# A change to a kernel

A Trainium2 kernel in raw Bass. Each change is traced through the code before it is run; then its result is given, and at the end why.

## The inputs

From the reference program:

~~~python
D_MODEL = 1024
BATCH = 1
SEQ = 1024
DEPTH = 2
DEC_BATCH = 8
DEC_SEQ = 16
PAST_LEN = 2048
CHUNK = 64
HEAD_DIM = 64
ROPE_THETA = 10000.0
NORM_EPS = 1e-6
Q_BLOCK = 128
NEG_INF = -1e30
SCALE = HEAD_DIM ** -0.5
A_Q_HEADS = 8
A_KV_HEADS = 2
A_GROUP = A_Q_HEADS // A_KV_HEADS
WINDOW = 128
WINDOW_CHUNKS = WINDOW // CHUNK
B_HEADS = 4
C_HEADS = 16
FORGET_BIAS_CENTER = 4.0
D_FF = -(-(8 * D_MODEL) // (3 * 256)) * 256
N_EVEN = (DEPTH + 1) // 2
N_ODD = DEPTH // 2
A_Q_W = A_Q_HEADS * HEAD_DIM
A_KV_W = A_KV_HEADS * HEAD_DIM
B_QK_W = 2 * B_HEADS * HEAD_DIM
B_V_W = B_HEADS * 2 * HEAD_DIM
AB_IN = A_Q_W + 2 * A_KV_W + 2 * B_QK_W + B_V_W
AB_OUT = A_Q_W + B_V_W
AB_SPLITS = (A_Q_W, A_Q_W + A_KV_W, A_Q_W + 2 * A_KV_W, A_Q_W + 2 * A_KV_W + B_QK_W, A_Q_W + 2 * A_KV_W + 2 * B_QK_W)
C_W = C_HEADS * HEAD_DIM
C_IN = 3 * C_W + C_HEADS
kernel_name = 'hybrid_streaming_encoder_step'
_drawn_inputs = setup_inputs
def setup_inputs(seed: int = 0) -> dict:
    key = jax.random.key(seed)
    ks = jax.random.split(key, 20)
    def nrm(k, shape, scale=1.0):
        return jax.random.normal(k, shape, jnp.float32) * scale
    win = min(WINDOW, PAST_LEN)
    return {
        'x_prompt': nrm(ks[0], (BATCH, SEQ, D_MODEL)),
        'x_sample': nrm(ks[1], (DEC_BATCH, DEC_SEQ, D_MODEL)),
        'cache_a_k': nrm(ks[2], (N_EVEN, DEC_BATCH, win, A_KV_HEADS, HEAD_DIM)),
        'cache_a_v': nrm(ks[3], (N_EVEN, DEC_BATCH, win, A_KV_HEADS, HEAD_DIM)),
        'cache_b_k': nrm(ks[4], (N_EVEN, DEC_BATCH, PAST_LEN, 2 * B_HEADS, HEAD_DIM)),
        'cache_b_v': nrm(ks[5], (N_EVEN, DEC_BATCH, PAST_LEN, B_HEADS, 2 * HEAD_DIM)),
        'cache_c_k': nrm(ks[6], (N_ODD, DEC_BATCH, PAST_LEN, C_HEADS, HEAD_DIM)),
        'cache_c_v': nrm(ks[7], (N_ODD, DEC_BATCH, PAST_LEN, C_HEADS, HEAD_DIM)),
        'cache_c_logf': jax.nn.log_sigmoid(FORGET_BIAS_CENTER + nrm(ks[8], (N_ODD, DEC_BATCH, PAST_LEN, C_HEADS))),
        'norm_gains': 1.0 + nrm(ks[9], (DEPTH, 4, D_MODEL), 0.02),
        'w_ab_in': nrm(ks[10], (N_EVEN, D_MODEL, AB_IN), D_MODEL ** -0.5),
        'w_ab_out': nrm(ks[11], (N_EVEN, AB_OUT, D_MODEL), AB_OUT ** -0.5),
        'a_sinks': nrm(ks[12], (N_EVEN, A_Q_HEADS), 0.5),
        'b_lambda': nrm(ks[13], (N_EVEN, 4, HEAD_DIM), 0.1),
        'b_subln': 1.0 + nrm(ks[14], (N_EVEN, 2 * HEAD_DIM), 0.02),
        'w_c_in': nrm(ks[15], (N_ODD, D_MODEL, C_IN), D_MODEL ** -0.5),
        'c_forget_bias': FORGET_BIAS_CENTER + nrm(ks[16], (N_ODD, C_HEADS), 0.1),
        'w_c_out': nrm(ks[17], (N_ODD, C_W, D_MODEL), C_W ** -0.5),
        'w_ffn_in': nrm(ks[18], (DEPTH, D_MODEL, 2 * D_FF), D_MODEL ** -0.5),
        'w_ffn_out': nrm(ks[19], (DEPTH, D_FF, D_MODEL), D_FF ** -0.5),
    }
def setup_inputs(seed=0):
    import zlib
    import numpy as np
    out = dict(_drawn_inputs(seed))
    spreads = {}
    factors = {'a_sinks': 8.0, 'b_lambda': 3.737, 'b_subln': 2.94}
    for name, (base, spread) in spreads.items():
        noise = np.random.default_rng([zlib.crc32(name.encode()), seed]).standard_normal(out[name].shape)
        drawn = base * np.exp(spread * noise) if base else spread * noise
        out[name] = __import__('jax').numpy.asarray(drawn.astype(out[name].dtype))
    for name, factor in factors.items():
        out[name] = (out[name] * factor).astype(out[name].dtype)
    return out
~~~

## The kernel

This version passes the check below. Parts that the changes do not touch are left out, as marked.

~~~python
import math
from contextlib import ExitStack, contextmanager
import numpy as np
import concourse.bass as bass
from concourse import mybir
F32 = mybir.dt.float32
F32R = mybir.dt.float32r
BF16 = mybir.dt.bfloat16
ALU = mybir.AluOpType
ACT = mybir.ActivationFunctionType
AX = mybir.AxisListType
P = 128
D = 1024
KT = D // P
PROMPT = 1024
TILES_P = PROMPT // P
TILES = TILES_P + 1
TOKENS = TILES * P
STREAMS, FRAMES, PAST = 8, 16, 2048
DH = 64
# ... lines 21 to 25 left out
A_Q, A_KV, B_H, C_H = 8, 2, 4, 16
# ... lines 27 to 33 left out
def rows(ap, count=P):
    return bass.AP(ap.tensor, ap.offset, [[0, count]] + [list(x) for x in ap.ap[1:]])
class Stage:
# ... lines 37 to 39 left out
        self.before = self.nc.snapshot_sems()
# ... lines 41 to 45 left out
    def sb(self, name, shape, dtype=F32):
        return self.ctx.enter_context(self.nc.sbuf_tensor(f"{self.name}_{name}", shape, dtype))
    def ps(self, name, shape, dtype=F32):
        return self.ctx.enter_context(self.nc.psum_tensor(f"{self.name}_{name}", shape, dtype))
    def sem(self, name):
        return self.nc.alloc_semaphore(f"{self.name}_{name}")
# ... lines 52 to 64 left out
AB_PIECES = ((KA, 256), (QA, 512), (QB, 512), (KB, 512), (VB, 512))
# ... lines 66 to 68 left out
def project_ab(nc, name, x_tile, gain, w, tables, q_hi, q_lo, q_sample, v, k_rows_out, v_rows_out, direct):
# ... lines 70 to 78 left out
    with Stage(nc, name) as st:
        ht_hi, ht_lo = st.sb("ht_hi", [P, KT, TOKENS], F32R), st.sb("ht_lo", [P, KT, TOKENS], F32R)
        x, h = st.sb("x", [P, slots, D]), st.sb("h", [P, 2, D])
        squares, g = st.sb("squares", [P, D]), st.sb("g", [P, D])
        ident, minus_half = st.sb("ident", [P, P]), st.sb("minus_half", [P, 1])
# ... lines 84 to 135 left out
        def _(sp):
# ... lines 137 to 140 left out
            def load_w(c, k):
                first, n = AB_PIECES[c]
# ... lines 143 to 363 left out
C_PIECES = ((3 * D - 332, 348, "f"), (D, 512, "k"), (D + 512, 512, "k"), (2 * D, 344, "v"), (2 * D + 344, 348, "v"),
            (0, 512, "q"), (512, 512, "q"))
def project_c(nc, name, ht_hi, ht_lo, w, bias, cache, q_hi, q_lo, q_sample, v, k_out, v_out, logf_prompt, logf_sample, ck, neg_c):
# ... lines 367 to 369 left out
    for c, (first, n, kind) in enumerate(C_PIECES):
# ... lines 371 to 382 left out
    with Stage(nc, name) as st:
# ... lines 384 to 387 left out
        ident = st.sb("ident", [P, P])
# ... lines 389 to 398 left out
        (setup, whi_done, wlo_done, mm_done, z_done, turned_done, cols_done, colslo_done, whole_done) = (st.sem(n) for n in (
            "setup", "whi_done", "wlo_done", "mm_done", "z_done", "turned_done", "cols_done", "colslo_done", "whole_done"))
        (b_loaded, past_loaded, zero_done, f_done, low_done, soft_done, logf_done, past_turned, past_copied,
         prompt_turned, prompt_done, logf_stored, new_loaded, sample_done, decay_stored) = (st.sem(n) for n in (
# ... lines 403 to 410 left out
        def row_stores(s):
            c, kind, t = steps[s]
            first, n, _ = C_PIECES[c]
# ... lines 414 to 419 left out
        def col_stores(s):
            c, kind, r = steps[s]
            at, j = col_number[s] % 2, C_PIECES[c][0] // P
            hi, lo = cols_hi[:, at].bitcast(F32), cols_lo[:, at].bitcast(F32)
# ... lines 424 to 442 left out
        def _(sp):
            def load_w(c, k):
                first, n, _ = C_PIECES[c]
                if c:
                    sp.wait_ge(wlo_done, KT * (c - 1) + k + 1)
                sp.dma_start(raw[:, k, 0:n], w_v[:, k, first:first + n]).then_inc(raw_loaded[k], 16)
# ... lines 449 to 464 left out
            for s, (c, kind, r) in enumerate(steps):
# ... lines 466 to 486 left out
                if s == logf_at + 6:
                    sp.wait_ge(prompt_done, 5)
                    sp.dma_start(ck[:, 0], logf_p[:].bitcast(F32)).then_inc(decay_stored, 16)
                    sp.dma_start(ck[:, 1], sum_p[:]).then_inc(decay_stored, 16)
# ... lines 491 to 550 left out
        def _(dve):
# ... lines 552 to 576 left out
            for s, (c, kind, r) in enumerate(steps):
# ... lines 578 to 581 left out
                if kind == "f":
                    dve.wait_ge(z_done, s + 1)
                    dve.tensor_tensor(zf[:, r, :], z[:, s % 2, n_v:n_v + C_H], b[:], ALU.add).then_inc(f_done, 1)
# ... lines 585 to 597 left out
                if s == logf_at + 1:
# ... lines 599 to 602 left out
                    dve.tensor_tensor_scan(sum_p[:], logf_p[:].bitcast(F32), zeros[0:C_H, 0:PROMPT], 0.0, ALU.add,
                                           ALU.add).then_inc(prompt_done, 1)
# ... lines 605 to 611 left out
                if s == logf_at + 3:
                    dve.wait_ge(new_loaded, 16 * STREAMS)
                    dve.wait_ge(past_copied, 4)
                    dve.tensor_tensor_scan(sum_s[:], logf_s[:], zeros[:], 0.0, ALU.add, ALU.add).then_inc(sample_done, 1)
# ... lines 616 to 622 left out
        def _(pe):
            def multiply(s):
                c, kind, r = steps[s]
# ... lines 626 to 635 left out
                for k in range(KT):
                    if s == 0:
                        pe.wait_ge(wlo_done, k + 1)
                    for j in range(3):
                        a, m = ht_lo if j == 2 else ht_hi, w_lo if j == 1 else w_hi
                        flags = dict(start=(k == 0 and j == 0), stop=(k == KT - 1 and j == 2))
                        if kind == "q":
                            block_of, token = slice(r // 3 * P, (r // 3 + 1) * P), slice(r % 3 * gw, (r % 3 + 1) * gw)
# ... lines 644 to 656 left out
            for s in range(len(steps)):
# ... lines 658 to 667 left out
                    last.then_inc(past_turned, 1)
                if s == logf_at:
                    pe.wait_ge(logf_done, 1)
# ... lines 671 to 677 stand in the diff
    first = [max(0, t - 1) if window else 0 for t in range(TILES_P)]
    count = [t + 1 - first[t] for t in range(TILES_P)]
    order = list(range(0, TILES_P, 2)) + list(range(TILES_P - 1, 0, -2))
# ... lines 681 to 684 left out
    for t in order:
        mine = []
        for a in range(0, count[t], 4):
            mine.append((g, a, min(a + 4, count[t])))
            g += 1
        unit_groups.append(mine)
    groups = g
    assert groups % 2 == 0
    with Stage(nc, name) as st:
        q_hi, k_both = st.sb("q_hi", [P, 2, PROMPT], F32R), st.sb("k_both", [P, 2, PROMPT], F32R)
        if ck is None:
            q_lo = st.sb("q_lo", [P, 2, PROMPT], F32R)
        else:
            q_lo, k_hi = (st.sb(n, [DH + 2, 2, PROMPT], F32R) for n in ("q_lo", "k_hi"))
            ones = st.sb("ones", [DH + 2, PROMPT])
        v = st.sb("v", [P, 2, TILES_P, dv])
        probs = st.sb("probs", [P, 4, PROMPT])
        probs_t = st.sb("probs_t", [P, 4, TILES_P, P])
        out = st.sb("out", [P, 2, TILES_P, dv])
        ident = st.sb("ident", [P, P])
        ident_b = st.sb("ident_b", [P, P], BF16)
        mask = st.sb("mask", [P, 2 * P], BF16)
        top, neg_top = st.sb("top", [P, 4]), st.sb("neg_top", [P, 4])
        total, inv = st.sb("total", [P, 4]), st.sb("inv", [P, 4])
        scores = st.ps("scores", [P, 2, PROMPT])
        turned = st.ps("turned", [P, 2, 4, P])
        pv = st.ps("pv", [P, 2, 512])
        setup = st.sem("setup")
        qk_loaded, loaded, stored, copied = (st.sems(n, 2) for n in ("qk_loaded", "loaded", "stored", "copied"))
# ... lines 714 to 720 stand in the diff
            sink_exp = st.sb("sink_exp", [P, 4])
            neg_sink_done, sink_exp_done, total_done = (
                st.sem(n) for n in ("neg_sink_done", "sink_exp_done", "total_done"))
        if diff:
            lam = st.sb("lam", [P, 4, DH])
            lam_sum, lam_exp, neg_lam = st.sb("lam_sum", [P, 2]), st.sb("lam_exp", [P, 2]), st.sb("neg_lam", [P, 1])
            lam_loaded, lam_done, lam_exp_done = (st.sem(n) for n in ("lam_loaded", "lam_done", "lam_exp_done"))
        block = st.block()
        def ahead(step, i, j, more):
            if j < units:
                step(i, j)
            elif more:
                step(i + 1, j - units)
        @block.sync
        def _(sp):
# ... lines 736 to 754 stand in the diff
                if sinks is not None:
                    s_i = sinks[0:1, bass.ds(2 * i + e, 1)]
                    sp.dma_start(sink[:, e:e + 1], rows(s_i)).then_inc(loaded[e], 16)
            def store(i, e):
# ... lines 759 to 761 left out
                sp.dma_start(o[0:PROMPT, bass.ds(o_cols(i, e), dv)].rearrange("(t p) d -> p t d", p=P),
                             out[:, e]).then_inc(stored[e], 16)
            for q in stored:
                sp.nop().then_inc(q, 16)
# ... lines 766 to 769 left out
            for i in range(trips - 1):
# ... lines 771 to 776 left out
            for e in range(2):
                store(trips - 1, e)
            sp.wait_ge(stored[1], 16 * (trips + 1))
            if not diff:
                sp.wait_ge(stored[0], 16 * (trips + 1))
        @block.gpsimd
        def _(pool):
# ... lines 784 to 795 left out
            else:
                pool.nop().then_inc(setup, 1)
# ... lines 798 to 800 left out
            if ck is not None:
                pool.memset(ones[DH:DH + 2], 1.0).then_inc(setup, 1)
                for e in range(2):
                    pool.wait_ge(setup, 7 + e)
                    pool.tensor_copy(q_lo[DH:DH + 2, e], ones[DH:DH + 2]).then_inc(setup, 1)
            else:
                pool.nop().then_inc(setup, 3)
# ... lines 808 to 811 left out
        def _(pe):
            pe.nop().then_inc(pv_done, 4)
            pe.wait_ge(setup, 9)
            def score(i, j):
                e, r, t = place(j)
                n = units * i + j
                if r == 0:
                    pe.wait_ge(qk_loaded[e], 16 * n_qk_loads * (i + 1))
# ... lines 820 to 831 left out
            def turn(i, j):
# ... lines 833 to 835 left out
                for g, a, b in unit_groups[r]:
                    pe.wait_ge(copied[g % 2], (groups // 2) * (2 * i + e) + g // 2 + 1)
# ... lines 838 to 840 left out
            def attend(i, j):
                e, r, t = place(j)
                n = units * i + j
                for g, a, b in unit_groups[r]:
                    pe.wait_ge(copied[g % 2], 1 + (groups // 2) * (2 * i + e) + g // 2 + 1)
# ... lines 846 to 875 left out
        def _(act):
            act.nop().then_inc(exp_done, 2)
            act.nop().then_inc(copied[1], 1)
# ... lines 879 to 906 left out
        def _(dve):
            dve.nop().then_inc(copied[0], 1)
            dve.nop().then_inc(out_done, 2)
            dve.nop().then_inc(inv_done, 4)
            if diff:
                dve.wait_ge(lam_loaded, 16)
                for x in range(2):
                    dve.tensor_tensor_reduce(lam[:, 2 * x, :], lam[:, 2 * x, :], lam[:, 2 * x + 1, :], 1.0, 0.0,
                                             ALU.mult, ALU.add, lam_sum[:, x:x + 1]).then_inc(lam_done, 1)
                dve.wait_ge(lam_exp_done, 1)
                dve.tensor_scalar(neg_lam[:], lam_exp[:, 1:2], lam_exp[:, 0:1], -LAM_INIT, ALU.subtract,
                                  ALU.add).then_inc(lam_done, 1)
# ... lines 919 to 940 left out
            def output(i, j):
# ... lines 942 to 945 left out
                if sinks is not None:
                    dve.wait_ge(sink_exp_done, 4 + n + 1)
                    dve.tensor_tensor(total_j, total_j, sink_exp[:, j % 4:j % 4 + 1], ALU.add).then_inc(total_done, 1)
# ... lines 949 to 954 left out
                dst, src = out[:, e, t, :], pv[:, j % 2, 0:dv]
                if diff and e == 1:
# ... lines 957 to 960 left out
                    dve.tensor_tensor(dst, src, out[:, 0, t, :], ALU.add).then_inc(out_done, 1)
# ... lines 962 to 970 left out
            if sinks is not None:
                dve.nop().then_inc(sink_exp_done, 4)
            maximum(0, 0)
            maximum(0, 1)
            maximum(0, 2)
            copy_even(0, 0)
# ... lines 977 to 985 stand in the diff
    U = STREAMS * groups
    assert U == (2 * B_H if diff else C_H)
    width, bank = 4 * P, 512
# ... lines 989 to 992 left out
    pairs = 4 * groups
# ... lines 994 to 1012 left out
    seq, count, emptied = {}, {}, {"act": 0, "dve": 0}
    engine_of = {}
    def use(key, engine, ops=1):
        seq[key] = len(seq)
        emptied[engine] += ops
        count[key], engine_of[key] = emptied[engine], engine
# ... lines 1019 to 1028 left out
            if u < U and s == 7:
                use(("sk", u, 0), "act")
                use(("sk", u, 1), "act")
    use(("fin", 0), "dve")
# ... lines 1033 to 1042 stand in the diff
        ident, ident_b, mask = st.sb("ident", [P, P]), st.sb("ident_b", [P, P], BF16), st.sb("mask", [P, P], BF16)
        neg_top = st.sb("neg_top", [P, 4])
        total, inv = st.sb("total", [P, S]), st.sb("inv", [P, S])
        scores_a, scores_b = st.ps("scores_a", [P, bank]), st.ps("scores_b", [P, 2 * bank])
# ... lines 1047 to 1061 left out
        qk_loaded, v_loaded, stored = st.sems("qk_loaded", 2), st.sems("v_loaded", 2), st.sems("stored", 4)
        kc_loaded, vc_loaded = st.sems("kc_loaded", 2 * parts), st.sems("vc_loaded", parts)
        (setup, turn_done, act_emptied, dve_emptied, scores_done, neg_done, exp_done, pv_done, inv_done, o_copied, back_done, out_done, pt_done, pt_copied) = (
            st.sem(n) for n in ("setup", "turn_done", "act_emptied", "dve_emptied", "scores_done", "neg_done",
                                "exp_done", "pv_done", "inv_done", "o_copied", "back_done", "out_done", "pt_done", "pt_copied"))
        (q_loaded, new_loaded, vnew_loaded, q_done, kt_done, ktn_done, s_done, s_copied, s_max_done, s_neg_done, s_exp_done, s_total_done, s_inv_done, s_pv_done,
         scaled, ot_done, ot_copied, s_stored) = (st.sem(n) for n in (
             "q_loaded", "new_loaded", "vnew_loaded", "q_done", "kt_done", "ktn_done", "s_done", "s_copied", "s_max_done", "s_neg_done", "s_exp_done", "s_total_done",
# ... lines 1070 to 1076 stand in the diff
            neg_lam, odd, weight = st.sb("neg_lam", [P, 2]), st.sb("odd", [P, 1]), st.sb("weight", [P, 1])
            inv_lam = st.sb("inv_lam", [P, S])
            o_first_head = st.sb("o_first_head", [P, 4, FRAMES])
            lam_loaded, lam_done, lam_exp_done, inv_lam_done, o_half = (
                st.sem(n) for n in ("lam_loaded", "lam_done", "lam_exp_done", "inv_lam_done", "o_half"))
# ... lines 1082 to 1087 stand in the diff
        def scores_of(n):
            return scores_a[:] if n % 2 == 0 else scores_b[:]
        def stream_of(u):
            return u % STREAMS
        def columns_of(u):
            return slice(u // STREAMS * width, (u // STREAMS + 1) * width)
        def frames_of(u):
            return slice(stream_of(u) * FRAMES, (stream_of(u) + 1) * FRAMES)
        def last_use(n):
            return seq[("p", n, len(group_of_step[n % S]) - 1)]
        @block.sync
        def _(sp):
            def load_qk(h):
# ... lines 1101 to 1118 stand in the diff
                c = v_cols(2 * p)
                sp.dma_start(vp[:, p % 2], v[0:PROMPT, c:c + P].rearrange("(t p) d -> p t d", p=P)).then_inc(
                    v_loaded[p % 2], 16)
            def store(k):
# ... lines 1123 to 1125 left out
                both = slice(a, b + 1, b - a)
                sp.wait_ge(out_done, 2 * (k + 1))
                sp.dma_start(o[0:PROMPT, c:c + P].rearrange("(t p) d -> p t d", p=P)[:, both],
                             out[:, both]).then_inc(stored[j], 16)
            def load_keys(u):
                if u >= 2:
                    sp.wait_ge(s_done, 2 * (u - 1))
                for x in range(parts):
                    sp.dma_start(kc[:, u % 2, 1 + per * x:1 + per * (x + 1)],
                                 k_cache[stream_of(u), x * span:(x + 1) * span, columns_of(u)].rearrange(
                                     "(t p) c -> p t c", p=P)).then_inc(kc_loaded[u % 2 * parts + x], 16)
            def load_new_keys(u):
                if u >= 1:
                    sp.wait_ge(ktn_done, u)
                sp.dma_start(kn[0:FRAMES], k_new[frames_of(u), columns_of(u)]).then_inc(new_loaded, 16)
            def load_bias(u):
# ... lines 1142 to 1146 left out
                first = stream_of(u) * C_H + 8 * (u // STREAMS)
                for a in range(4):
                    sp.dma_start(bias[Q * a:Q * a + 8, u % 2, 0:bank],
                                 neg_c[first:first + 8, a * bank:(a + 1) * bank]).then_inc(bias_loaded[u % 2], 16)
                sp.dma_start(bias[Q:Q + 8, u % 2, bank:], neg_c[first:first + 8, PAST:]).then_inc(bias_loaded[u % 2], 16)
            def load_values(u):
                if u >= 1:
                    sp.wait_ge(s_pv_done, u)
                sp.dma_start(vn[:], v_new[frames_of(u), columns_of(u)]).then_inc(vnew_loaded, 16)
# ... lines 1156 to 1158 left out
            def load_q(g):
                if g >= 1:
                    sp.wait_ge(q_done, 8 * g)
                first, streams = q_first + g // 2 * width, slice(g % 2 * P // 2, (g % 2 + 1) * P // 2)
# ... lines 1163 to 1204 left out
            sp.wait_ge(dve_emptied, count[("fin", 0)])
            sp.wait_ge(act_emptied, count[("fin", 1)])
            sp.dma_start(o[PROMPT:TOKENS, o_first:o_first + pairs * P], s_out[:]).then_inc(s_stored, 16)
            sp.wait_ge(s_stored, 16)
        @block.gpsimd
        def _(pool):
# ... lines 1211 to 1226 left out
                pool.tensor_copy(halves[0:DH], ident[0:DH, 0:DH]).then_inc(setup, 1)
                pool.wait_ge(setup, 6)
                pool.tensor_copy(halves[DH:P], ident[DH:P, DH:P]).then_inc(setup, 1)
            else:
# ... lines 1231 to 1241 stand in the diff
                pool.memset(select[:], 0.0).then_inc(setup, 1)
            else:
                pool.nop().then_inc(setup, 5)
# ... lines 1245 to 1249 left out
        def _(pe):
            def ring_slot(key):
                r = seq[key]
                if r >= ring:
                    old = key_at[r - ring]
                    pe.wait_ge(emptied_sem[engine_of[old]], count[old])
                return turned[:, r % ring]
            def wait_emptied(wanted):
                for engine in ("act", "dve"):
                    most = max([count[key] for key in wanted if engine_of[key] == engine], default=0)
                    if most:
                        pe.wait_ge(emptied_sem[engine], most)
            def score(n):
# ... lines 1263 to 1266 left out
                if n % S == 0:
                    pe.wait_ge(qk_loaded[e], 16 * n_qk_loads * (h // 2 + 1))
# ... lines 1269 to 1286 left out
            def attend(k):
# ... lines 1288 to 1296 left out
                first = 0 if diff else h % 2 * dv
# ... lines 1298 to 1531 left out
        def _(dve):
# ... lines 1533 to 1550 left out
            def output(k):
# ... lines 1552 to 1558 left out
                second = diff and h % 2 == 1
                if second:
                    dve.wait_ge(inv_lam_done, S * (h // 2) + 2 * j + 2)
                for e in range(2):
                    n = 2 * k + e
                    src = o_back[:, e * dv:(e + 1) * dv]
                    if second:
                        dst = out[:, tile_at(n)]
                        dve.scalar_tensor_tensor(out=dst, in0=src, scalar=inv_lam[:, n % S:n % S + 1], in1=dst,
                                                 op0=ALU.mult, op1=ALU.add).then_inc(out_done, 1)
                    else:
                        first = 0 if diff else h % 2 * dv
# ... lines 1571 to 1593 left out
            def maximum_sample(u, x):
                if x == 0:
                    dve.wait_ge(act_emptied, count[("sk", u, 1)])
# ... lines 1597 to 1607 left out
            def inverse_sample(u):
                dve.wait_ge(s_exp_done, 2 * (u + 1))
                dve.tensor_tensor(s_total[:, 0:1], s_total[:, 0:1], s_total[:, 1:2], ALU.add).then_inc(s_total_done, 1)
# ... lines 1611 to 1622 left out
            def copy_out(u):
# ... lines 1624 to 1626 left out
                if diff:
                    dve.tensor_copy(o_first_head[:], o_turn[:, :, 0, :]).then_inc(o_half, 1)
                    dve.wait_ge(o_half, u + 1)
                    dve.tensor_tensor(out_t[:, 4 * g:4 * g + 4, frames_of(u)], o_first_head[:], o_turn[:, :, 1, :],
                                      ALU.add).then_inc(ot_copied, 1)
                else:
                    for hd in range(2):
                        part = slice(DH * hd, DH * hd + DH)
                        dve.tensor_scalar(out_t[part, 4 * g:4 * g + 4, frames_of(u)], o_turn[part, :, hd, :], 1.0, None,
                                          ALU.mult).then_inc(ot_copied, 1)
            def products_lambda():
                dve.wait_ge(lam_loaded, 32)
                for x in range(2):
                    dve.tensor_tensor_reduce(lam[:, 2 * x, :], lam[:, 2 * x, :], lam[:, 2 * x + 1, :], 1.0, 0.0,
                                             ALU.mult, ALU.add, lam_sum[:, x:x + 1]).then_inc(lam_done, 1)
            def weights_lambda():
                dve.wait_ge(lam_exp_done, 1)
                for x in range(2):
                    dve.tensor_scalar(neg_lam[:, x:x + 1], lam_exp[:, 1:2], lam_exp[:, 0:1], -LAM_INIT - x, ALU.subtract,
                                      ALU.add).then_inc(lam_done, 1)
# ... lines 1647 to 1652 stand in the diff
            for u in range(U + 1):
                for s in range(S):
                    n = S * u + s
# ... lines 1656 to 1684 left out
def sample_window(nc, name, q_sample, k_cache, v_cache, k_new, v_new, sinks, o):
# ... lines 1686 to 1688 left out
    with Stage(nc, name) as st:
# ... lines 1690 to 1694 left out
        probs = st.sb("probs", [P, STREAMS, keys])
        probs_t, probs_tn = st.sb("probs_t", [P, STREAMS, P]), st.sb("probs_tn", [FRAMES, STREAMS, P])
        sink, neg_sink = st.sb("sink", [P, 1]), st.sb("neg_sink", [P, 1])
        top, neg_top, total, inv, sink_top, sink_exp = (
            st.sb(n, [P, STREAMS]) for n in ("top", "neg_top", "total", "inv", "sink_top", "sink_exp"))
        out_t, out = st.sb("out_t", [P, A_GROUP, P]), st.sb("out", [P, A_KV, A_GROUP, DH])
        ident = st.sb("ident", [P, P])
        k_ps, s_ps, p_ps = st.ps("k_ps", [P, 3, 512]), st.ps("s_ps", [P, 3, 512]), st.ps("p_ps", [P, 2, 512])
        pn_ps, o_ps, back = k_ps, s_ps, s_ps[:, 2]
        (setup, k_loaded, v_loaded, q_loaded, sink_loaded, sink_done, q_done, k_turned, kt_done, s_done, top_done,
         neg_done, sink_top_done, exp_done, sink_exp_done, total_done, inv_done, norm_done, p_turned, pt_done, pv_done,
         o_done, o_turned, out_done, stored) = (st.sem(n) for n in (
# ... lines 1707 to 1716 left out
        def _(sp):
            sp.dma_start(kc[:], k_cache.rearrange("b k c -> k b c")).then_inc(k_loaded, 16)
            sp.dma_start(kn[:], k_new.rearrange("(b f) c -> f b c", f=FRAMES)).then_inc(k_loaded, 16)
# ... lines 1720 to 1724 left out
            sp.dma_start(vc[:], v_cache.rearrange("b k c -> k b c")).then_inc(v_loaded, 16)
            sp.dma_start(vn[:], v_new.rearrange("(b f) c -> f b c", f=FRAMES)).then_inc(v_loaded, 16)
            sp.wait_ge(out_done, 1)
            sp.dma_start(o[PROMPT:TOKENS, 0:A_Q * DH], out[:].rearrange("p a g d -> p (a g d)")).then_inc(stored, 16)
# ... lines 1729 to 1784 left out
        def _(dve):
# ... lines 1786 to 1798 left out
            for g, (a, b) in enumerate(trios):
                dve.wait_ge(s_done, g + 1)
                dve.tensor_reduce(top[:, a:b], trio(s_ps, g), AX.X, ALU.max, negate=True).then_inc(top_done, 1)
                dve.wait_ge(top_done, g + 1)
                dve.tensor_scalar(neg_top[:, a:b], top[:, a:b], neg_sink[:], None, ALU.min).then_inc(neg_done, 1)
                dve.wait_ge(neg_done, g + 1)
                dve.tensor_scalar(sink_top[:, a:b], neg_top[:, a:b], sink[:], None, ALU.add).then_inc(sink_top_done, 1)
            for g, (a, b) in enumerate(trios):
                dve.wait_ge(sink_exp_done, g + 1)
                dve.wait_ge(exp_done, b)
                dve.tensor_tensor(total[:, a:b], total[:, a:b], sink_exp[:, a:b], ALU.add).then_inc(total_done, 1)
# ... lines 1810 to 1812 left out
                for x in range(a, b):
                    dve.tensor_scalar(probs[:, x], probs[:, x], inv[:, x:x + 1], None, ALU.mult).then_inc(norm_done, 1)
# ... lines 1815 to 1824 left out
def merge(nc, name, o, w, gain, x_in, x_out, gain_next, ht_hi, ht_lo, load_next, subnorm=None):
    with Stage(nc, name) as st:
# ... lines 1827 to 1832 left out
        ident, minus_half = st.sb("ident", [P, P]), st.sb("minus_half", [P, B_H])
# ... lines 1834 to 1838 left out
        (setup, g_loaded, whi_done, wlo_done, turned_done, hi_done, lo_done, mm_done, total_done,
         inv_done, z_done, sum_done, total_x_done, inv_x_done, h_done, h_turned, hhi_done, hlo_done) = (
             st.sem(n) for n in (
# ... lines 1842 to 1844 left out
        if subnorm is not None:
# ... lines 1846 to 1848 left out
            sub_total_done, sub_inv_done, sub_done = (st.sem(n) for n in ("sub_total_done", "sub_inv_done", "sub_done"))
        first = D - B_H * P
# ... lines 1851 to 1853 left out
        def _(sp):
# ... lines 1855 to 1865 left out
            sp.dma_start(g[:], rows(gain)).then_inc(g_loaded, 16)
# ... lines 1867 to 1885 left out
        def _(pool):
# ... lines 1887 to 1900 left out
            def add(t):
                pool.wait_ge(x_loaded[t % 2], 16 * (t // 2 + 1))
                pool.wait_ge(z_done, t + 1)
                pool.tensor_tensor(z[:, t % 2], z[:, t % 2], x[:, t % 2], ALU.add).then_inc(sum_done, 1)
# ... lines 1905 to 2082 left out
def feed_forward(nc, name, x_in, ht_hi, ht_lo, first_raw, first_loaded, w_in, w_out, gain, x_out, gain_next=None):
    following = gain_next is not None
    pieces = D_FF // P
    groups, gw = 3, TOKENS // 3
    with Stage(nc, name) as st:
# ... lines 2088 to 2104 left out
        first_hi, first_lo = st.sem("first_hi"), st.sem("first_lo")
# ... lines 2106 to 2111 left out
        ident, minus_half = st.sb("ident", [P, P]), st.sb("minus_half", [P, 1])
        total, inv, total_x, inv_x = (st.sb(n, [P, TILES]) for n in ("total", "inv", "total_x", "inv_x"))
        x_loaded = st.sems("x_loaded", 2)
        (setup, g_loaded, total_done, inv_done, scaled, sum_done, stored, total_x_done, inv_x_done,
         h_done, h_turned, hhi_done, hlo_done) = (st.sem(n) for n in (
# ... lines 2117 to 2122 left out
        def _(sp):
# ... lines 2124 to 2126 left out
            with sp.Fori(0, pieces // 2 - 1) as i:
                for s in range(2):
                    f = 2 * i + s
                    sp.wait_ge(lo_done, f + 3)
                    for u in range(2):
                        sp.dma_start(raw[s][:, :, u, :], g_in[:, :, u, bass.ds(f * P + 2 * P, P)]).then_inc(raw_loaded[s], 16)
                sp.wait_ge(olo_done, i + 2)
                sp.dma_start(raw_o[:], w_out_v[:, bass.ds(2 * i + 2, 2), :]).then_inc(ol_loaded, 16)
# ... lines 2135 to 2138 left out
            sp.dma_start(g, rows(gain)).then_inc(g_loaded, 16)
# ... lines 2140 to 2149 left out
        def _(act):
# ... lines 2151 to 2194 left out
            def high(t):
                for half, ks in halves:
                    act.wait_ge(h_turned, 2 * t + half + 1)
                    act.activation(ht_hi[:, ks, t * P:(t + 1) * P], turned[:, half], ACT.Copy).then_inc(hhi_done, 1)
# ... lines 2199 to 2207 left out
        def _(dve):
            dve.nop().then_inc(lo_done, 2)
            dve.nop().then_inc(prod_done, 3)
            dve.nop().then_inc(actlo_done, 2)
            dve.nop().then_inc(olo_done, 1)
            dve.nop().then_inc(added, 2)
# ... lines 2214 to 2238 left out
            def add(i, t):
                for half in range(2):
# ... lines 2241 to 2244 left out
                    dve.tensor_tensor(part, part, down[:, half, :], ALU.add).then_inc(added, 1)
# ... lines 2246 to 2286 left out
        def _(pool):
# ... lines 2288 to 2295 left out
            for t in range(TILES + 1):
                if t < TILES:
                    norm(t, total, inv, total_done, inv_done)
                if t >= 1:
                    pool.wait_ge(x_loaded[(t - 1) % 2], 16 * ((t - 1) // 2 + 1))
                    pool.wait_ge(scaled, t)
                    pool.tensor_tensor(y[:, t - 1], y[:, t - 1], x[(t - 1) % 2], ALU.add).then_inc(sum_done, 1)
# ... lines 2303 to 2305 left out
        def _(pe):
            pe.nop().then_inc(up_done, 6)
            pe.nop().then_inc(down_done, outs)
# ... lines 2309 to 2358 left out
def rope_table():
    prompt = np.arange(PROMPT)
# ... lines 2361 to 2378 left out
            sp.dma_start(raw[:, :, u, :], g_in[:, :, u, 0:P]).then_inc(raw_loaded, 16)
    return load
def build(nc, a, out):
# ... lines 2382 to 2389 stand in the diff
    neg_c = nc.dram_tensor("neg_c", (P, PAST + FRAMES), F32, kind="Internal").ap()
    ka_new = nc.dram_tensor("ka_new", (P, A_KV * DH), F32, kind="Internal").ap()
    xp, xs = a["x_prompt"][0], a["x_sample"].rearrange("s f d -> (s f) d")
    gains = a["norm_gains"]
    def gain(layer, which):
        return gains[layer, which:which + 1, :]
    def flat(ap):
        return ap[0].rearrange("s t h d -> (s t) (h d)")
    def by_stream(ap):
        return ap[0].rearrange("s t h d -> s t (h d)")
    def columns(st):
        return st.sb("ht_hi", [P, KT, TOKENS], F32R), st.sb("ht_lo", [P, KT, TOKENS], F32R)
    def tile_of(prompt, sample):
        return lambda t: prompt[t * P:(t + 1) * P] if t < TILES_P else sample
    samples = slice(PROMPT, TOKENS)
    x0 = tile_of(xp, xs)
    keep = WIN - FRAMES
    direct = [
        (by_stream(out["a_k_sample"])[:, 0:keep], by_stream(a["cache_a_k"])[:, FRAMES:]),
        (by_stream(out["a_v_sample"])[:, 0:keep], by_stream(a["cache_a_v"])[:, FRAMES:]),
    ]
    b_k_out, b_v_out = (tile_of(flat(out[f"b_{n}_prompt"]), flat(out[f"b_{n}_sample"])) for n in "kv")
    def new_frames(name, src):
        return [(by_stream(out[name])[s, keep:], src[s * FRAMES:(s + 1) * FRAMES]) for s in range(STREAMS)]
    def k_rows_out(c, t, src):
# ... lines 2415 to 2421 left out
    def v_rows_out(c, t, src):
        if AB_PIECES[c][0] == VB:
            return [(b_v_out(t), src)]
# ... lines 2425 to 2437 stand in the diff
        ht_hi, ht_lo = columns(st)
        raw, raw_loaded = st.sb("raw", [P, KT, 2, P]), st.sem("raw_loaded")
        merge(nc, "abm", o_ab, a["w_ab_out"][0], gain(0, 1), x0, lambda t: x1[t * P:(t + 1) * P], gain(0, 2),
# ... lines 2441 to 2451 stand in the diff
    with Stage(nc, "m1") as st:
        ht_hi, ht_lo = columns(st)
        raw, raw_loaded = st.sb("raw", [P, KT, 2, P]), st.sem("raw_loaded")
        merge(nc, "cm", o_c, a["w_c_out"][0], gain(1, 1), lambda t: x2[t * P:(t + 1) * P], lambda t: x3[t * P:(t + 1) * P],
              gain(1, 2), ht_hi, ht_lo, first_weights(raw, raw_loaded, a["w_ffn_in"][1]))
        feed_forward(nc, "f1", x3, ht_hi, ht_lo, raw, raw_loaded, a["w_ffn_in"][1], a["w_ffn_out"][1], gain(1, 3), tile_of(yp, ys))
INPUTS = ["x_prompt", "x_sample", "cache_a_k", "cache_a_v", "cache_b_k", "cache_b_v", "cache_c_k",
          "cache_c_v", "cache_c_logf", "norm_gains", "w_ab_in", "w_ab_out", "a_sinks", "b_lambda",
          "b_subln", "w_c_in", "c_forget_bias", "w_c_out", "w_ffn_in", "w_ffn_out"]
OUTPUTS = [
    ("y_prompt", (1, PROMPT, D)), ("y_sample", (STREAMS, FRAMES, D)),
    ("a_k_prompt", (1, 1, WIN, A_KV, DH)), ("a_v_prompt", (1, 1, WIN, A_KV, DH)),
    ("b_k_prompt", (1, 1, PROMPT, 2 * B_H, DH)), ("b_v_prompt", (1, 1, PROMPT, B_H, 2 * DH)),
    ("c_k_prompt", (1, 1, PROMPT, C_H, DH)), ("c_v_prompt", (1, 1, PROMPT, C_H, DH)),
    ("c_logf_prompt", (1, 1, PROMPT, C_H)),
# ... lines 2467 to 2471 left out
def kernel(**inputs):
# ... lines 2473 to 2476 left out
    arrays.update(rope_table=rope_table(), frame_mask=frame_mask(), odd_heads=odd_heads(), head_rows=head_rows())
    a = {n: nc.dram_tensor(f"in_{n}", x.shape, F32, kind="ExternalInput").ap() for n, x in arrays.items()}
# ... lines 2479 to 2482 left out
~~~

## The check

Each version is built for the chip and then run in the instruction-level simulator with its race detector on. The run must end, and the outputs must be finite and agree with the reference within bounds. A version can fail by a data race, a semaphore race, a deadlock, NaN or inf, wrong values, a read of memory that it has not written, or a refusal by the build. The simulator fills memory that was never written with NaN and refuses most reads of bytes that still belong to an earlier tile.

## Change 1, to the kernel above

~~~diff
--- before.py
+++ after.py
@@ -671,7 +671,7 @@
                     for t in range(TILES_P):
                         last = pe.transpose(p_ps[:, t * P:(t + 1) * P], logf[:, t, :], ident[:])
                     last.then_inc(prompt_turned, 1)
-def prompt_attention(nc, name, trips, q_rows, k_rows, v_cols, o_cols, hi, lo, y, o, dv, window=False,
+def prompt_attention(nc, name, trips, q_rows, k_rows, v_cols, o_cols, planes, y, o, dv, window=False,
                      causal=False, sinks=None, b_lambda=None, ck=None):
     units = 2 * TILES_P
     diff = b_lambda is not None
@@ -714,7 +714,7 @@
         scores_done, top_done, neg_done, exp_done, turned_done, pv_done, inv_done, out_done = (
             st.sem(n) for n in ("scores_done", "top_done", "neg_done", "exp_done", "turned_done",
                                 "pv_done", "inv_done", "out_done"))
-        n_qk_loads = 6 if ck is None else 7
+        n_qk_loads = 3
         n_loads = 1 + (sinks is not None)
         if sinks is not None:
             sink, neg_sink = st.sb("sink", [P, 2]), st.sb("neg_sink", [P, 2])
@@ -736,19 +736,10 @@
             if diff:
                 sp.dma_start(lam[:], rows(b_lambda.rearrange("(a n) d -> a (n d)", a=1))).then_inc(lam_loaded, 16)
             def load_qk(i, e):
-                k, q = bass.ds(k_rows(i, e), DH), bass.ds(q_rows(i, e), DH)
-                upper, lower = slice(0, DH), slice(DH, P)
-                sp.dma_start(k_both[upper, e].bitcast(F32), hi[k]).then_inc(qk_loaded[e], 16)
-                sp.dma_start(q_hi[upper, e].bitcast(F32), hi[q]).then_inc(qk_loaded[e], 16)
-                sp.dma_start(k_both[lower, e].bitcast(F32), lo[k]).then_inc(qk_loaded[e], 16)
-                sp.dma_start(q_hi[lower, e].bitcast(F32), hi[q]).then_inc(qk_loaded[e], 16)
-                sp.dma_start(q_lo[upper, e].bitcast(F32), lo[q]).then_inc(qk_loaded[e], 16)
-                if ck is None:
-                    sp.dma_start(q_lo[lower, e].bitcast(F32), lo[q]).then_inc(qk_loaded[e], 16)
-                else:
-                    sp.dma_start(k_hi[upper, e].bitcast(F32), hi[k]).then_inc(qk_loaded[e], 16)
-                    sp.dma_start(k_hi[DH:DH + 2, e].bitcast(F32), ck[bass.ds(2 * i + e, 1)].rearrange(
-                        "h a n -> (h a) n")).then_inc(qk_loaded[e], 16)
+                k, q = k_rows(i, e), q_rows(i, e)
+                sp.dma_start(k_both[:, e].bitcast(F32), paired(planes, k, DH, True)).then_inc(qk_loaded[e], 16)
+                sp.dma_start(q_hi[:, e].bitcast(F32), paired(planes, q, DH, False)).then_inc(qk_loaded[e], 16)
+                sp.dma_start(q_lo[:, e].bitcast(F32), paired(planes[1:2], q, DH, False)).then_inc(qk_loaded[e], 16)
             def load(i, e):
                 sp.dma_start(v[:, e], y[0:PROMPT, bass.ds(v_cols(i, e), dv)].rearrange(
                     "(t p) d -> p t d", p=P)).then_inc(loaded[e], 16)
@@ -977,9 +968,13 @@
             for i in range(trips - 1):
                 trip(i, True)
             trip(trips - 1, False)
+def paired(planes, first, count, second):
+    top = planes[0, first:first + count]
+    step = planes[1].offset - planes[0].offset if second else 0
+    return bass.AP(top.tensor, top.offset, [list(top.ap[0]), [step, 2], list(top.ap[1])])
 def strided(ap, offset, *dims):
     return bass.AP(ap.tensor, ap.offset + offset, [list(ap.ap[0])] + [list(d) for d in dims])
-def joint_attention(nc, name, groups, hi, lo, k_first, v, v_cols, dv, q_sample, q_first, k_cache, v_cache, k_new, v_new,
+def joint_attention(nc, name, groups, planes, k_first, v, v_cols, dv, q_sample, q_first, k_cache, v_cache, k_new, v_new,
                     o, o_first, ck=None, neg_c=None, row_mask=None, selector=None, row_odd=None, b_lambda=None):
     diff = b_lambda is not None
     S = TILES_P
@@ -1033,10 +1028,9 @@
     use(("fin", 1), "act")
     key_at = {r: key for key, r in seq.items()}
     with Stage(nc, name) as st:
-        q_rows_lo = P if ck is None else DH + 2
         q_hi, k_both = st.sb("q_hi", [P, 2, PROMPT], F32R), st.sb("k_both", [P, 2, PROMPT], F32R)
-        q_lo = st.sb("q_lo", [q_rows_lo, 2, PROMPT], F32R)
-        k_hi = k_both if ck is None else st.sb("k_hi", [DH + 2, 2, PROMPT], F32R)
+        q_lo = st.sb("q_lo", [P, 2, PROMPT], F32R)
+        k_hi = k_both if ck is None else st.sb("k_hi", [P, 2, PROMPT], F32R)
         vp = st.sb("vp", [P, 2, TILES_P, P])
         probs, probs_t = st.sb("probs", [P, 2, PROMPT]), st.sb("probs_t", [P, 2, TILES_P, 2, P])
         out, o_turn = st.sb("out", [P, TILES_P, P]), st.sb("o_turn", [P, 2 * P])
@@ -1070,7 +1064,7 @@
              "s_inv_done", "s_pv_done", "scaled", "ot_done", "ot_copied", "s_stored"))
         out_ops = 1 if diff else 2
         emptied_sem = {"act": act_emptied, "dve": dve_emptied}
-        n_qk_loads = 6 if ck is None else 7
+        n_qk_loads = 3 if ck is None else 5
         if diff:
             lam = st.sb("lam", [P, 4, DH])
             lam_sum, lam_exp = st.sb("lam_sum", [P, 2]), st.sb("lam_exp", [P, 2])
@@ -1082,6 +1076,7 @@
         else:
             bias = st.sb("bias", [P, 2, bank + FRAMES])
             halves = st.sb("halves", [P, DH])
+            ones, rows_set = st.sb("ones", [P, 1]), st.sem("rows_set")
             later, select = st.sb("later", [P, FRAMES]), st.sb("select", [P, P])
             bias_loaded, later_loaded = st.sems("bias_loaded", 2), st.sem("later_loaded")
         block = st.block()
@@ -1101,18 +1096,17 @@
                 e = h % 2
                 if h >= 2:
                     sp.wait_ge(scores_done, S * (h - 1))
-                q, k = slice(q_first + h * DH, q_first + (h + 1) * DH), slice(k_first + h * DH, k_first + (h + 1) * DH)
-                upper, lower = slice(0, DH), slice(DH, P)
-                sp.dma_start(k_both[upper, e].bitcast(F32), hi[k]).then_inc(qk_loaded[e], 16)
-                sp.dma_start(q_hi[upper, e].bitcast(F32), hi[q]).then_inc(qk_loaded[e], 16)
-                sp.dma_start(k_both[lower, e].bitcast(F32), lo[k]).then_inc(qk_loaded[e], 16)
-                sp.dma_start(q_hi[lower, e].bitcast(F32), hi[q]).then_inc(qk_loaded[e], 16)
-                sp.dma_start(q_lo[upper, e].bitcast(F32), lo[q]).then_inc(qk_loaded[e], 16)
+                q, k = q_first + h * DH, k_first + h * DH
+                sp.dma_start(k_both[:, e].bitcast(F32), paired(planes, k, DH, True)).then_inc(qk_loaded[e], 16)
+                sp.dma_start(q_hi[:, e].bitcast(F32), paired(planes, q, DH, False)).then_inc(qk_loaded[e], 16)
                 if ck is None:
-                    sp.dma_start(q_lo[lower, e].bitcast(F32), lo[q]).then_inc(qk_loaded[e], 16)
-                else:
-                    sp.dma_start(k_hi[upper, e].bitcast(F32), hi[k]).then_inc(qk_loaded[e], 16)
-                    sp.dma_start(k_hi[DH:DH + 2, e].bitcast(F32), ck[h]).then_inc(qk_loaded[e], 16)
+                    sp.dma_start(q_lo[:, e].bitcast(F32), paired(planes[1:2], q, DH, False)).then_inc(qk_loaded[e], 16)
+                    return
+                if h == 0:
+                    sp.wait_ge(rows_set, 3)
+                sp.dma_start(q_lo[0:P:2, e].bitcast(F32), planes[1, q:q + DH]).then_inc(qk_loaded[e], 16)
+                sp.dma_start(k_hi[0:P:2, e].bitcast(F32), planes[0, k:k + DH]).then_inc(qk_loaded[e], 16)
+                sp.dma_start(k_hi[1:4:2, e].bitcast(F32), ck[h]).then_inc(qk_loaded[e], 16)
             def load_v(p):
                 if p >= 2:
                     sp.wait_ge(pv_done, S * (p - 1))
@@ -1231,11 +1225,8 @@
                 pool.nop().then_inc(setup, 2)
             pool.wait_ge(setup, 7)
             if ck is not None:
-                ones = probs[DH:DH + 2, 0]
-                pool.memset(ones, 1.0).then_inc(setup, 1)
-                for e in range(2):
-                    pool.wait_ge(setup, 8 + e)
-                    pool.tensor_copy(q_lo[DH:DH + 2, e], ones).then_inc(setup, 1)
+                pool.tensor_tensor(ones[:], ident[:, 1:2], ident[:, 3:4], ALU.add).then_inc(setup, 1)
+                pool.nop().then_inc(setup, 2)
                 pool.wait_ge(setup, 10)
                 pool.memset(bias[:], 0.0).then_inc(setup, 1)
                 pool.wait_ge(setup, 11)
@@ -1647,6 +1638,13 @@
                 dve.wait_ge(lam_done, 4)
                 dve.tensor_scalar(weight[:], odd[:], neg_lam[:, 1:2], 1.0, ALU.mult, ALU.add).then_inc(lam_done, 1)
                 dve.wait_ge(lam_done, 5)
+            if ck is not None:
+                empty = probs[:, 0:2]
+                dve.memset(empty, 0.0).then_inc(rows_set, 1)
+                dve.wait_ge(rows_set, 1)
+                dve.tensor_copy(k_hi[:], empty).then_inc(rows_set, 1)
+                dve.wait_ge(setup, 8)
+                dve.tensor_scalar(q_lo[:], empty, ones[:], None, ALU.add).then_inc(rows_set, 1)
             maximum(0)
             maximum(1)
             maximum(2)
@@ -2382,8 +2380,8 @@
     x1, x2, x3 = (nc.dram_tensor(f"x{i}", (TOKENS, D), F32, kind="Internal").ap() for i in range(1, 4))
     v_ab = nc.dram_tensor("v_ab", (TOKENS, 640), F32, kind="Internal").ap()
     v_c = nc.dram_tensor("v_c", (TOKENS, D), F32, kind="Internal").ap()
-    hi_ab, lo_ab = (nc.dram_tensor(n, (13 * P, PROMPT), F32, kind="Internal").ap() for n in ("hi_ab", "lo_ab"))
-    hi_c, lo_c = (nc.dram_tensor(n, (2 * D, PROMPT), F32, kind="Internal").ap() for n in ("hi_c", "lo_c"))
+    planes_ab = nc.dram_tensor("planes_ab", (2, 13 * P, PROMPT), F32, kind="Internal").ap()
+    planes_c = nc.dram_tensor("planes_c", (2, 2 * D, PROMPT), F32, kind="Internal").ap()
     qs_ab, qs_c = (nc.dram_tensor(n, (D, P), F32, kind="Internal").ap() for n in ("qs_ab", "qs_c"))
     o_ab, o_c = (nc.dram_tensor(n, (TOKENS, D), F32, kind="Internal").ap() for n in ("o_ab", "o_c"))
     ck = nc.dram_tensor("ck", (C_H, 2, PROMPT), F32, kind="Internal").ap()
@@ -2425,13 +2423,13 @@
         if t == TILES_P - 1:
             return [(flat(out["a_v_prompt"]), src)]
         return new_frames("a_v_sample", src) if t == TILES_P else []
-    project_ab(nc, "abp", x0, gain(0, 0), a["w_ab_in"][0], a["rope_table"], hi_ab, lo_ab, qs_ab, v_ab, k_rows_out, v_rows_out, direct)
+    project_ab(nc, "abp", x0, gain(0, 0), a["w_ab_in"][0], a["rope_table"], planes_ab[0], planes_ab[1], qs_ab, v_ab, k_rows_out, v_rows_out, direct)
     prompt_attention(nc, "pa", A_Q // 2, lambda i, e: (2 * i + e) * DH, lambda i, e: D + (i // 2) * DH,
-                     lambda i, e: (i // 2) * DH, lambda i, e: (2 * i + e) * DH, hi_ab, lo_ab, v_ab, o_ab, DH,
+                     lambda i, e: (i // 2) * DH, lambda i, e: (2 * i + e) * DH, planes_ab, v_ab, o_ab, DH,
                      window=True, sinks=a["a_sinks"])
     sample_window(nc, "sa", qs_ab, by_stream(a["cache_a_k"]), by_stream(a["cache_a_v"]), ka_new,
                   v_ab[samples, 0:P], a["a_sinks"], o_ab)
-    joint_attention(nc, "jb", 1, hi_ab, lo_ab, D + P, v_ab, lambda h: P + h // 2 * P, P, qs_ab, 512,
+    joint_attention(nc, "jb", 1, planes_ab, D + P, v_ab, lambda h: P + h // 2 * P, P, qs_ab, 512,
                     by_stream(a["cache_b_k"]), by_stream(a["cache_b_v"]), flat(out["b_k_sample"]), v_ab[samples, P:],
                     o_ab, A_Q * DH, row_odd=a["odd_heads"], b_lambda=a["b_lambda"][0])
     with Stage(nc, "m0") as st:
@@ -2441,11 +2439,11 @@
               ht_hi, ht_lo, first_weights(raw, raw_loaded, a["w_ffn_in"][0]), subnorm=a["b_subln"])
         feed_forward(nc, "f0", x1, ht_hi, ht_lo, raw, raw_loaded, a["w_ffn_in"][0], a["w_ffn_out"][0], gain(0, 3),
                      lambda t: x2[t * P:(t + 1) * P], gain_next=gain(1, 0))
-        project_c(nc, "c", ht_hi, ht_lo, a["w_c_in"][0], a["c_forget_bias"], a["cache_c_logf"][0], hi_c, lo_c, qs_c, v_c,
+        project_c(nc, "c", ht_hi, ht_lo, a["w_c_in"][0], a["c_forget_bias"], a["cache_c_logf"][0], planes_c[0], planes_c[1], qs_c, v_c,
                   tile_of(flat(out["c_k_prompt"]), flat(out["c_k_sample"])),
                   tile_of(flat(out["c_v_prompt"]), flat(out["c_v_sample"])), out["c_logf_prompt"][0, 0],
                   out["c_logf_sample"][0].rearrange("s f h -> (s f) h"), ck, neg_c)
-    joint_attention(nc, "jc", 2, hi_c, lo_c, D, v_c, lambda h: h * DH, DH, qs_c, 0, by_stream(a["cache_c_k"]),
+    joint_attention(nc, "jc", 2, planes_c, D, v_c, lambda h: h * DH, DH, qs_c, 0, by_stream(a["cache_c_k"]),
                     by_stream(a["cache_c_v"]), flat(out["c_k_sample"]), v_c[samples], o_c, 0, ck=ck, neg_c=neg_c,
                     row_mask=a["frame_mask"], selector=a["head_rows"])
     yp, ys = out["y_prompt"][0], out["y_sample"].rearrange("s f d -> (s f) d")
~~~

### Trace

1. Hunks in order.
- `prompt_attention` takes `planes` instead of `hi, lo`.
- `n_qk_loads = 3` there (semaphore `qk_loaded`).
- Its `load_qk`: three full-partition DMAs into `k_both`, `q_hi`, `q_lo`; the `ck` branch is removed.
- New `paired`, a DRAM pattern; `joint_attention` takes `planes`.
- `q_lo` and `k_hi` become `[P, 2, PROMPT]`.
- `n_qk_loads = 3 if ck is None else 5`.
- New `ones` `[P, 1]` and semaphore `rows_set` (ck branch).
- Joint `load_qk`: paired loads, a wait on `rows_set`, three DMAs into partition-stepped slices.
- Pool: `ones` from `ident` columns 1 and 3; `setup` increments.
- DVE: memset of `probs[:, 0:2]`, fills of `k_hi` and `q_lo`.
- `build`: `planes_ab`, `planes_c` replace four tensors, and the calls follow.

2. What `paired` delivers. The pattern is `[row, 64], [step, 2], [1, 1024]`, so destination partition 2r+s gets row `first+r` of plane s (`second` true) or of the same plane twice (step 0).
- `k_both`: partition 0 hi[k0], 1 lo[k0], 127 lo[k63]. `q_hi`: partitions 2r and 2r+1 hold hi[q r].
- Contraction over partitions gives q_hi·k_hi + q_hi·k_lo, as before.
- `paired(planes[1:2], q, DH, False)`: index 0 of the slice is plane 1, and `planes[1]` is not evaluated with `second` false. The product with `k_both` gives q_lo·(k_hi + k_lo), as before.
- Both sides hold 128×1024 elements. The step of 0 is on the source; the Trainium skill, DMA: Bandwidth & Descriptors, says a source may repeat and only a destination must name each element once.
- Bounds: jb, h=7: `k = 1152 + 448 = 1600`, ending at 1664 = 13·128. jc, h=15: `k = 1024 + 960`, ending at 2048. pa, i=3: `k = 1024 + 64`. All inside one plane.

3. Counts on `qk_loaded`. Each DMA adds 16. pa: three DMAs give 48 per trip, and `16 * n_qk_loads * (i + 1)` is 48, 96, up to 192 at i=3. jb: 48 per head on semaphore `e`, wait `48 * (h // 2 + 1)`. jc: two plus three DMAs, 80 per head; waits 80 at h=0 and 1, 320 at h=6, 640 at h=15. Could loads of head h+2 fill the count for head h? `sp.wait_ge(scores_done, S * (h - 1))` holds them back until earlier scores end. Counts agree. `prompt_attention` is called only with `ck` None, so the removed branch took no live wait with it; its indices are Python integers from `range`.

4. `setup` in jc. The old block added 1 + 2 = 3, from 7 to 10. The new one adds 1 and then 2, also 10. Is 8 reachable without the write of `ones`? `pool.nop().then_inc(setup, 2)` follows the `tensor_tensor` with no wait between them. The Trainium skill, PSUM — Partial Sum Buffer, states that a nop is a sequencer instruction, which waits only for dispatch of earlier instructions and whose increment is no completion signal. So `setup` can go 7 → 9 by the nop while the `tensor_tensor` is in flight. `dve.wait_ge(setup, 8)` is then met by the nop's increment. In the other order it is met by the `tensor_tensor` increment, 7 → 8. Two different increments can meet the same wait.

5. Consequence. After that wait DVE runs `tensor_scalar(q_lo[:], empty, ones[:], None, ALU.add)`, which reads `ones`. In the order where the nop fires first, nothing orders Pool's write of `ones` before this read. The later `pool.wait_ge(setup, 10)` needs both increments and is sound, but it guards Pool only. The printed kernel uses nops mostly to pre-load counters before any producer, or in branches with no producer beside them; here one stands directly behind a producer that a smaller threshold relies on. Whether the checker orders a nop's increment after the preceding Pool instruction is not printed. If it does, 8 is met only by the real write.

6. The read of `ident`. `pool.wait_ge(setup, 7)` precedes `ident[:, 1:2]`, `ident[:, 3:4]`. The lines that build `ident` (1211 to 1226) are left out; the printed `halves` copies read `ident` before that wait, so it is written earlier. The sum is 1 at partitions 1 and 3, 0 elsewhere. Both inputs are SBUF, start at partition 0, and are legal for Pool.

7. `rows_set`. Memset gives 1; `dve.wait_ge(rows_set, 1)` comes before any other increment can be issued, so only the memset meets it. The copy and the `tensor_scalar` bring it to 3. SP waits for 3 at h=0 before the stepped DMAs into `q_lo` and `k_hi`. For h=1 the same sequencer has already passed that wait, and the fills cover both `e`. PE reads the filled odd partitions after `qk_loaded`, which depends on DMAs issued after the wait, for e=0 and e=1. No cycle: DVE needs only `setup` from Pool, and Pool's printed waits are on `setup` alone.

8. Reuse of `probs` as zero source. ACT later writes `probs`. Its exp follows scores, which follow `qk_loaded`, which follows `rows_set` at 3, which follows both DVE reads. The chain orders the overwrite.

9. Values in jc. `q_lo`: even partitions lo[q r], partitions 1 and 3 hold 1, other odd ones 0. `k_hi`: even partitions hi[k r], `[1:4:2]` = partitions 1 and 3 take the two rows of `ck[h]`, others 0. The product is q_lo·k_hi + ck0 + ck1, as with rows 64 and 65 before. Destinations of the two `k_hi` DMAs are disjoint partitions, even against odd. This needs the second matmul to use all 128 partitions; those lines (1269 to 1286) are left out, and `q_rows_lo` was removed without a hunk there, so they do not name it.

10. Legality of `q_lo[0:P:2, e]`. The step of two partitions is in dim 0 of a DMA destination. The Trainium skill, DMA: Bandwidth & Descriptors, warns of partition steps in non-leading dims; it says the partition comes from dim 0 and does not say whether a step of 2 is refused there. This stays open as a possible refusal. The fills write F32R tiles from a compute engine, the same form as the removed Pool copy, with the F32 input converted on write.

11. Space. Widening from 66 to 128 partitions leaves bytes per partition unchanged at 8 KiB per tile; `ones` adds 4 bytes.

12. Weighing. Layout, counts, bounds and values close. The fault shown by the printed lines is in steps 4 and 5: `dve.wait_ge(setup, 8)` can be met by the nop's 2 or by the producer's 1, and the wait is reached before the read of `ones`, so a semaphore race ranks above the data race on `ones`. A refusal of the stepped DMA is possible but not shown. A pass depends on the nop being ordered behind the `tensor_tensor`. The forecast is a semaphore race on `setup` in jc.

Verdict before the run: it fails with a semaphore race (chance of passing: 42 in 100).

### Result

The version failed with a semaphore race.

~~~text
SemaphoreRace: DVE (I-24875) waits for semaphore $120 jc_setup >= 8, which can be met by Pool (I-17121) (incremented it to 1), Pool (I-17123) (incremented it to 2), Pool (I-17127) (incremented it to 3), Pool (I-17129) (incremented it to 4), Pool (I-17133) (incremented it to 5), Pool (I-17135) (incremented it to 6), Pool (I-17137) (incremented it to 7), Pool (I-17139) (incremented it to 8) and also by Pool (I-17121) (incremented it to 1), Pool (I-17123) (incremented it to 2), Pool (I-17127) (incremented it to 3), Pool (I-17129) (incremented it to 4), Pool (I-17133) (incremented it to 5), Pool (I-17135) (incremented it to 6), Pool (I-17137) (incremented it to 7), Pool (I-17140) (incremented it to 10): on hardware the wait may pass after either.
~~~

## Trying a fix

Step 4 found it: I-17139 is the `tensor_tensor` that writes `ones` (7 to 8), I-17140 the unordered nop (to 10), and I-24875 `dve.wait_ge(setup, 8)`. The nop must follow the counted increment, so Pool needs its own wait for 8 between them.

~~~diff
--- before.py
+++ after.py
@@ -1227,4 +1227,5 @@
             if ck is not None:
                 pool.tensor_tensor(ones[:], ident[:, 1:2], ident[:, 3:4], ALU.add).then_inc(setup, 1)
+                pool.wait_ge(setup, 8)
                 pool.nop().then_inc(setup, 2)
                 pool.wait_ge(setup, 10)
~~~

Pool now passes 8 only after `ones` is written, so the nop's increment follows the eight increments that the DVE wait counts. The total stays 10 and later thresholds hold. No cycle arises, because Pool waits only for its own instruction. The remaining risk is a fault hidden by the first: a left-out score line that still limits the second product's partitions, or a race on the stepped loads. The build already accepted those slices. Chance of passing: 87 in 100.

The patched version passed the check.

The run confirms that Pool's wait for 8 removes the race and that no second fault was hidden in the simulator; the patched version was not run on a chip. The patch cures the fault: the nop's increment now comes after the write of `ones` has completed. It gives up nothing of the change, and no overlap that counts, since `pool.wait_ge(setup, 10)` already held Pool there. The try's "must" and "needs" are too strong: a DVE wait for 10 in place of 8 would count both increments and also order the read of `ones` after its write.

## Why change 1 failed

The deciding rule comes from the message and the settled behaviour of the check: an increment that a wait did not count is safe when it is ordered after the wait or after the increments that the wait counted. The nop's was ordered after neither. Before the change, `pool.wait_ge(setup, 8 + e)` stood ahead of each copy's increment. By the PSUM page that step 4 names, a chip is exposed as well: `q_lo` could be filled wrongly (not run).

The trace in hindsight. Steps 4 and 5 decided it, and they hold.

The message settles step 5's doubt: the checker does not order the nop's increment behind the preceding Pool instruction. Step 10's possible refusal did not occur: the patched version leaves `q_lo[0:P:2, e]` unchanged, builds and passes, while its behaviour on a chip is not run. Steps 6 and 9 rested on left-out lines (the writes of `ident`, the partitions of the second matmul), as did step 3's reuse ordering for `prompt_attention`; the patched version is consistent with them in the simulator.

To carry over. Where a change pads a semaphore count with a nop directly behind a producing instruction, test every wait on that semaphore against the total without the producer's increment. A threshold that can be reached with the nop's increment in place of the producer's does not order the reader after the write, unless the nop's increment is ordered after the producer's increment or after the reader's wait.
